# A change to a kernel

A Trainium2 kernel in raw Bass. Each change is traced through the code before it is run; then its result is given, and at the end why.

## The inputs

From the reference program:

~~~python
D_MODEL = 1024
BATCH = 1
SEQ = 256
DEPTH = 2
CONV_CH = D_MODEL // 2
CONV_WIDTH = 31
SB_HEADS = 8
SB_HEAD_DIM = 64
SB_WIDTH = SB_HEADS * SB_HEAD_DIM
Q_BLOCK = 128
EV_IN = 2 * CONV_CH + 3 * SB_WIDTH
EV_OUT_IN = CONV_CH + SB_WIDTH
LRU_WIDTH = D_MODEL
LRU_BLOCKS = 8
LRU_BLOCK_SIZE = LRU_WIDTH // LRU_BLOCKS
LRU_CONV_WIDTH = 4
LRU_C = 8.0
N_GROUPS = 4
EXPERTS_PER_GROUP = 4
N_EXPERTS = N_GROUPS * EXPERTS_PER_GROUP
TOP_K = 2
GROUP_SCORE_K = 2
D_FF_EXPERT = 512
MOE_BLOCK = 128
N_EVEN = (DEPTH + 1) // 2
N_ODD = DEPTH // 2
EPS = 1e-6
HEAD_DIM = 64
D_ATTN = 512
N_ATTN_HEADS = D_ATTN // HEAD_DIM
D_SGU = 512
N_SGU_GROUPS = 4
SGU_GROUP_DIM = D_SGU // N_SGU_GROUPS
CHUNK = 128
D_MIX = D_ATTN + D_SGU
D_IN = 3 * D_ATTN + 2 * D_SGU
D_FF = 2816
DILATED_PATTERNS = ((128, 1), (512, 4), (2048, 16))
ROPE_THETA = 500000.0
ROPE_DIM = HEAD_DIM // 4
NEG_INF = -1e30
_first_inputs = second_inputs
_narrow_inputs = second_inputs
_drawn_inputs = setup_inputs
def setup_inputs(seed=0):
    out = dict(first_inputs(seed))
    for name, value in second_inputs(seed + 1).items():
        if name != "x":
            out[name + "_2"] = value
    return out
def setup_inputs(seed=0):
    import zlib
    import numpy as np
    out = dict(_drawn_inputs(seed))
    spreads = {}
    factors = {'od_rg_b': 8.0, 'od_ig_b': 3.741}
    for name, (base, spread) in spreads.items():
        noise = np.random.default_rng([zlib.crc32(name.encode()), seed]).standard_normal(out[name].shape)
        drawn = base * np.exp(spread * noise) if base else spread * noise
        out[name] = __import__('jax').numpy.asarray(drawn.astype(out[name].dtype))
    for name, factor in factors.items():
        out[name] = (out[name] * factor).astype(out[name].dtype)
    return out
~~~

## The kernel

This version passes the check below. Parts that the changes do not touch are left out, as marked.

~~~python
from contextlib import ExitStack
import numpy as np
import concourse.bass as bass
from concourse import mybir
F32 = mybir.dt.float32
F32R = mybir.dt.float32r
ALU = mybir.AluOpType
ACT = mybir.ActivationFunctionType
X = mybir.AxisListType.X
T = 256
D = 1024
KC = D // 128
NE = 16
DFF = 2816
EPS = 1e-6
CAP = 128
# ... lines 17 to 22 stand in the diff
SHAPES = {
    "x": (1, T, D), "c": (1, D), "mod_w": (2, D, 6 * D), "mod_b": (2, 6 * D),
    "mix_norm_g": (2, D), "ffn_norm_g": (2, D), "ev_in_w": (1, D, 2560), "ev_dw_w": (1, 31, 512),
    "ev_dw_b": (1, 512), "ev_ln_g": (1, 512), "ev_ln_b": (1, 512), "ev_q_g": (1, 64), "ev_k_g": (1, 64),
    "ev_out_w": (1, D, D), "od_in_w": (1, D, 2 * D), "od_conv_w": (1, 4, D), "od_conv_b": (1, D),
    "od_rg_w": (1, 8, 128, 128), "od_rg_b": (1, D), "od_ig_w": (1, 8, 128, 128), "od_ig_b": (1, D),
    "od_lam": (1, D), "od_out_w": (1, D, D), "router_w": (D, NE), "router_b": (NE,),
    "ex_w1": (2, NE, D, 512), "ex_w3": (2, NE, D, 512), "ex_w2": (2, NE, 512, D),
    "norm_ffn1_2": (2, D), "ffn1_w_gate_2": (2, D, DFF), "ffn1_w_up_2": (2, D, DFF),
    "ffn1_w_down_2": (2, DFF, D), "norm_mix_2": (2, D), "w_in_2": (2, D, 2560),
    "sgu_ln_g_2": (2, 512), "sgu_ln_b_2": (2, 512), "sgu_w_2": (2, 4, 128, 128), "sgu_b_2": (2, 4, 128),
    "out_norm_attn_2": (2, 512), "out_norm_sgu_2": (2, 512), "w_out_2": (2, D, D),
    "norm_ffn2_2": (2, D), "ffn2_w_gate_2": (2, D, DFF), "ffn2_w_up_2": (2, D, DFF),
    "ffn2_w_down_2": (2, DFF, D), "final_norm_2": (D,),
}
def constants():
    p = np.arange(128)[:, None]
    f = np.arange(128)[None, :]
    out = {
        "ident": p == f,
        "ones": np.ones((128, 128)),
# ... lines 44 to 49 stand in the diff
    cnt, neg = [], []
    for th in range(2):
        q = th * 128 + p
        k = np.arange(T)[None, :]
        n = (np.abs(q - k) <= 64).astype(np.float32) + ((q - k) % 4 == 0) + ((q - k) % 16 == 0)
        cnt.append(n)
        neg.append(np.where(n > 0, 0.0, NEG))
    out["cnt"] = np.concatenate(cnt, 1)
    out["neg"] = np.concatenate(neg, 1)
    inv = np.float32(500000.0) ** (-np.arange(0, 16, 2, dtype=np.float32) / np.float32(16))
    ang = np.concatenate([(th * 128 + p).astype(np.float32) * inv[None, :] for th in range(2)], 1)
    out["cos"] = np.cos(ang.astype(np.float32))
    out["sin"] = np.sin(ang.astype(np.float32))
    i = np.arange(4)[:, None]
    j = np.arange(4)[None, :]
    out["first"] = np.broadcast_to((j < i).astype(np.float32).reshape(1, 16), (128, 16))
    out["eps"] = np.full((128, 1), EPS)
    return {n: np.ascontiguousarray(a, dtype=np.float32) for n, a in out.items()}
EVEN_MODS = ((0, 2), (0, 3), (0, 4), (0, 5), (1, 0), (1, 1))
ODD_MODS = ((1, 2), (1, 3), (1, 4), (1, 5))
def weight_plan():
    plan = []
    def by_cols(name, idx, rows, c0, n, split=True):
        kg = min(GRAN // n, rows // 128)
        for r in range(0, rows // 128, kg):
            plan.append(((name, idx, r * 128, c0), split, kg, n))
    def by_rows(name, idx, r0, k):
        kg = min(2, k)
# ... lines 78 to 80 left out
        for half in range(2):
            by_cols("mod_w", (l,), D, v * D + half * 512, 512, False)
    def square(name, idx, c0=0, n=2):
        for half in range(n):
# ... lines 85 to 121 left out
class Queue:
    def __init__(self, name, chained):
        self.name, self.chained = name, chained
        self.items, self.sem, self.n, self.last = [], None, 0, None
    def stage(self, sem):
        self.sem, self.n = sem, 0
    def add(self, fn, waits, signal=True, chain=None):
        waits = list(waits)
        if (self.chained if chain is None else chain) and self.last is not None:
            waits.append(self.last)
        tok = None
        if signal:
            self.n += 1
            tok = (self.sem, self.n)
            self.last = tok
        self.items.append((fn, waits, self.sem if signal else None, 1))
        return tok
    def enter(self, flag, tok, sem):
        self.items.append(("if", flag, [tok, self.last], None))
        self.kept = (self.sem, self.n, self.last)
        self.sem, self.n, self.last = sem, 0, None
    def leave(self):
        self.items.append((None, [self.last], None, 0))
        self.items.append(("end", None, None, None))
        self.sem, self.n, self.last = self.kept
    def add_dma(self, fn, waits, sem, value):
        self.items.append((fn, list(waits), sem, 16))
        return (sem, value)
    def emit(self, eng):
        self.run(eng, iter(self.items), {})
    def run(self, eng, items, seen):
        def wait(waits):
            for w in waits:
# ... lines 155 to 160 left out
        for item in items:
# ... lines 162 to 169 left out
            fn, waits, sem, inc = item
            wait(waits)
            if fn is None:
                continue
            ins = fn(eng)
            if sem is not None:
                ins.then_inc(sem, inc)
class Bank:
    def __init__(self, t):
# ... lines 179 to 185 stand in the diff
        base = [(nc.sbuf_base + 63) // 64 * 64]
        def sb(name, *shape, dt=F32, at=None):
            where = base[0] if at is None else at
            t = nc.alloc_sbuf_tensor_at(name, [128, *shape], dt, offset=where)
            if at is None:
                base[0] += (4 * int(np.prod(shape)) + 63) // 64 * 64
            return t
        def sem(name):
            return ctx.enter_context(nc.semaphore(name))
        PE, AC, VE, PO, SP = Queue("pe", False), Queue("act", True), Queue("dve", True), Queue("pool", True), Queue("sp", False)
        def stage(name):
            MARKS.append((name, PE.mm))
            for q in (PE, AC, VE, PO):
                q.stage(sem(f"s_{q.name}_{name}"))
        PE.mm = PE.inside = 0
        def pe(fn, *w, sig=False):
            PE.mm += PE.inside == 0
            return PE.add(fn, w, signal=sig)
# ... lines 204 to 207 left out
        def po(fn, *w):
            return PO.add(fn, w)
        def mm(o, lhsT, rhs, start, stop, *w, sig=False):
            return pe(lambda e: e.matmul(o, lhsT, rhs, start=start, stop=stop, skip_group_check=True), *w, sig=sig)
# ... lines 212 to 215 left out
        def tr(o, i, *w, sig=False):
            return pe(lambda e: e.transpose(o, i, ident), *w, sig=sig)
        def act(o, i, func, *w, **kw):
            return ac(lambda e: e.activation(o, i, func, **kw), *w)
        def tt(o, a, b, op, *w, chain=None):
            return ve(lambda e: e.tensor_tensor(o, a, b, op), *w, chain=chain)
        def ts(o, a, s1, s2, op0, op1, *w, chain=None):
            if s2 is None:
                return ve(lambda e: e.tensor_scalar(o, a, s1, None, op0), *w, chain=chain)
            return ve(lambda e: e.tensor_scalar(o, a, s1, s2, op0, op1), *w, chain=chain)
        def stt(o, a, s, b, op0, op1, *w, chain=None):
            return ve(lambda e: e.scalar_tensor_tensor(out=o, in0=a, scalar=s, in1=b, op0=op0, op1=op1), *w, chain=chain)
        def red(o, i, op, *w):
            return ve(lambda e: e.tensor_reduce(o, i, X, op), *w)
        def recip(o, i, *w):
            return ve(lambda e: e.reciprocal(o, i), *w)
        def vcopy(o, i, *w):
            return ve(lambda e: e.tensor_copy(o, i), *w)
        def bc(ap, n, axis=1):
            a = ap.unsqueeze(axis)
            shape = list(a.shape)
            shape[axis] = n
            return a.to_broadcast(shape)
        consts = {n: a.shape[1] for n, a in constants().items()}
        cst = sb("cst", sum(consts.values()))
        C, at = {}, 0
# ... lines 242 to 244 left out
        ident, ones = C["ident"], C["ones"]
        eps = C["eps"]
        xres = sb("xres", 2, D)
        hT = [sb(f"hT{i}", KC, T, dt=F32R) for i in "hl"]
        at = base[0]
# ... lines 250 to 254 left out
        rows = sb("rows", 4, 128)
        cols = sb("cols", 4, 128)
        crow = sb("crow", 128)
        identr = sb("identr", 128, dt=F32R)
# ... lines 259 to 263 left out
        small = sb("small", 512)
# ... lines 265 to 278 left out
        raws = [(sb(f"raw{i}", GRAN), sem(f"s_raw{i}")) for i in range(NRAW)]
        pairs = [[sb(f"pair{i}{n}", GRAN, dt=F32R) for n in "hl"] for i in range(NPAIR)]
        assert base[0] <= nc.sbuf_usable_end, base[0]
        banks = [Bank(ctx.enter_context(nc.psum_tensor(f"bank{i}", [128, 512], F32))) for i in range(8)]
        def region(at, *shape):
            n = int(np.prod(shape))
            a = arena[:, at:at + n]
            if len(shape) == 1:
                return a
            names = "abcd"[:len(shape)]
# ... lines 289 to 295 stand in the diff
                n = src.shape[0]
                AC.add_dma(lambda e, at=at, n=n, src=src: e.dma_start(rows[at:at + n, k, :], src), [], s_rows, 0)
                row_tile.n += 16
                at += n
            return at
        row_tile.n = 0
        def flat(name):
            a = A[name]
            k = len(a.shape)
            if k == 1:
                return a.rearrange("(k p) -> k p", p=128)
# ... lines 307 to 315 stand in the diff
                                       "norm_ffn1_2", "norm_mix_2", "sgu_b_2", "out_norm_attn_2")])
        n3 = row_tile(3, [flat(n) for n in ("out_norm_sgu_2", "norm_ffn2_2")])
        t_rows = (s_rows, row_tile.n)
        t_x = AC.add_dma(lambda e: e.dma_start(xres[:, :, :], A["x"].rearrange("a (t p) d -> p (a t) d", p=128)),
                         [], s_x, 16)
        nbc = 0
        for dst, src in ((qkg[:, 0, :], A["ev_q_g"][0, :]), (qkg[:, 1, :], A["ev_k_g"][0, :]),
                         (rb[:, :], A["router_b"])):
            AC.add_dma(lambda e, dst=dst, src=src: e.dma_start(dst, src.partition_broadcast(128)), [], s_bc, 0)
            nbc += 16
        AC.add_dma(lambda e: e.dma_start(rw[:, :, :], A["router_w"].rearrange("(k p) n -> p k n", p=128)),
                   [], s_bc, 0)
        t_bc = (s_bc, nbc + 16)
        plan = weight_plan()
        grans = [Granule() for _ in plan]
        at_raw, at_pair, at_take = [0], [0], [0]
        pair_of, raw_free = [], []
        def source(key):
            name, idx, r0, c0 = key
# ... lines 335 to 340 left out
        def issue():
# ... lines 342 to 349 left out
            key, split, k, n = plan[i]
# ... lines 351 to 354 left out
            else:
                name, idx, r0, c0 = key
# ... lines 357 to 371 left out
        def convert():
# ... lines 373 to 377 left out
            if m >= NPAIR:
                w = grans[splits[m - NPAIR]].free
                if w is None:
                    return False
            _, _, k, n = plan[i]
            t = raws[i % NRAW][0][:, 0:k * n]
            hi, lo = (p[:, 0:k * n] for p in pairs[m % NPAIR])
            a = ac(lambda e: e.activation(hi, t, ACT.Copy), grans[i].raw, *w)
            cut = int(k * n * share[0]) // 128 * 128
            v = [tt(lo[:, cut:], t[:, cut:], hi[:, cut:].bitcast(F32), ALU.subtract, a)]
            if cut:
                v.append(po(lambda e: e.tensor_tensor(lo[:, 0:cut], t[:, 0:cut], hi[:, 0:cut].bitcast(F32), ALU.subtract), a))
            grans[i].tok = v
            grans[i].views = [shape_of(p, k, n) for p in pairs[m % NPAIR]]
            raw_free[i] = v
            at_pair[0] += 1
            return True
# ... lines 395 to 402 stand in the diff
            g = grans[i]
            g.split, g.k, g.n = plan[i][1:]
            if not g.split:
                g.tok, g.views = [g.raw], [shape_of(raws[i % NRAW][0], g.k, g.n)]
            def release(tok):
                g.free = [tok]
                if not g.split:
# ... lines 410 to 419 stand in the diff
            i = turns.get(key, 0)
            turns[key] = i + 1
            return banks[among[i % len(among)]]
        def take(b):
            w, b.free = b.free, []
            return w
        def free(b, *toks):
            b.free = b.free + [t for t in toks if t is not None]
        def pair(t, *idx):
            return [x[idx] for x in t]
        def tok_major(src, name, idx, c0, bs, *waits, rows=D):
            ws = [take(b) for b in bs]
            K = rows // 128
            for r, g in weight(name, idx, rows, c0, 512):
                for th, b in enumerate(bs):
                    for c in range(g.k):
                        t = mm3(b.t[:, :], [x[:, r + c, th * 128:(th + 1) * 128] for x in src],
                                [x[:, c, :] for x in g.views], r + c == 0, r + c == K - 1,
                                *g.tok, *waits, *ws[th], sig=c == g.k - 1)
                    bs[th].done = t
                g.release(t)
            return [b.done for b in bs]
        def chan_major(src, name, idx, c0, n, bs, *waits):
            ws = [take(b) for b in bs]
            for r, g in weight(name, idx, D, c0, n):
                for f in range(n // 128):
                    o = bs[f // 2].t[:, (f % 2) * T:(f % 2 + 1) * T]
                    for c in range(g.k):
                        t = mm3(o, [x[:, c, f * 128:(f + 1) * 128] for x in g.views], [x[:, r + c, :] for x in src],
                                r + c == 0 and f % 2 == 0, r + c == KC - 1,
                                *g.tok, *waits, *ws[f // 2], sig=c == g.k - 1)
                    bs[f // 2].done = t
                g.release(t)
            return [b.done for b in bs]
        def split(dst, src, *w):
            a = act(dst[0], src, ACT.Copy, *w)
# ... lines 456 to 463 stand in the diff
            for th in range(2):
# ... lines 465 to 478 stand in the diff
                    a = act(hi, b.t[:, 0:T], ACT.Copy, t, *waits, *state.get("hT_free", []), scale=scale[:, c:c + 1])
                    e = stt(lo, b.t[:, 0:T], scale[:, c:c + 1], hi.bitcast(F32), ALU.mult, ALU.subtract, a)
                elif c % 2:
                    e = act(o, b.t[:, 0:T], ACT.Identity, t, *waits, scale=scale[:, c:c + 1], bias=shift[:, c:c + 1])
                else:
                    e = ts(o, b.t[:, 0:T], scale[:, c:c + 1], shift[:, c:c + 1], ALU.mult, ALU.add, t, *waits)
                    e0 = e
                free(b, e)
                if pairs and shift is not None and c % 4 == 3:
                    h4 = slice(c - 3, c + 1)
                    e = split(pair(hT, slice(None), h4), hf[:, h4, :], e, e0, *state.get("hT_free", []))
            state["arena"] = t
            state["hT"] = [e] if pairs else [e, e0]
# ... lines 492 to 505 stand in the diff
        c_dw = cols[:, 1, 0:124].rearrange("p (t k) -> p t k", k=4)
        c_dwb = cols[:, 1, 124:128]
        c2, at2 = {}, 0
        for n, w in (("ln_g", 4), ("ln_b", 4), ("cw", 32), ("cb", 8), ("rgb", 8), ("igb", 8), ("lam", 8),
                     ("ffn1", 16), ("mix", 16), ("sgub", 8), ("attn", 8)):
# ... lines 511 to 523 stand in the diff
                self.todo = [(l, v, half) for l, v in vectors for half in range(2)]
                self.bs, self.n, self.turns, self.tok = bs, 0, None, {}
            def turn(self):
                if self.turns is None:
                    return
                l, v, half, b, a, row, slot = self.turns
                self.turns = None
                for f in range(4):
                    t = pe(lambda e, f=f: e.transpose(b.t[:, f:f + 1], row[0:1, f * 128:(f + 1) * 128], ident[0:1, 0:1]),
# ... lines 533 to 535 left out
                o = modc[:, l, k, 4 * half:4 * half + 4]
                t = tt(o, b.t[:, 0:4], c_modb[:, l, v, 4 * half:4 * half + 4], ALU.add, t, t_cols)
                free(b, t)
                if v in (1, 4):
                    g = (c_mix if v == 1 else c_ffn)[:, l, 4 * half:4 * half + 4]
# ... lines 541 to 543 left out
            def half(self):
                l, v, half = self.todo.pop(0)
# ... lines 546 to 574 left out
            def fill(self, n):
                for _ in range(min(n, len(self.todo))):
                    self.half()
            def finish(self):
                self.fill(99)
                self.turn()
        gn = [0, 0]
        def residual(name, idx, gate, *waits):
            done = []
            for nh in range(2):
                bs = [bank(4, 5, 6, 7) for _ in range(2)]
                tb = tok_major(catT, name, idx, nh * 512, bs, *waits)
                for th in range(2):
                    b, t = bs[th], tb[th]
                    o = xres[:, th, nh * 512:(nh + 1) * 512]
                    if gate is None:
                        t2 = tt(o, b.t[:, :], o, ALU.add, t)
                        free(b, t2)
                    else:
                        tmp = acc[:, th, nh * 512:(nh + 1) * 512]
                        t2 = tt(tmp, b.t[:, :], gate[:, nh * 512:(nh + 1) * 512], ALU.mult, t)
                        free(b, t2)
                        t2 = tt(o, o, tmp, ALU.add)
# ... lines 598 to 601 left out
        class Feed:
            def __init__(self):
                self.pending, self.n, self.last_u = None, 0, {}
            def down(self):
                w2, us, buf, nf, first, last, evac = self.pending
                self.pending = None
                name, idx, r0 = w2
# ... lines 609 to 623 left out
            def group(self, w1, w3, w2, c0, nf, first, last, evac):
# ... lines 625 to 629 left out
                t3 = chan_major(hT, *w3, c0, nf * 128, b3)
# ... lines 631 to 643 left out
            def finish(self):
                self.down()
        feed = Feed()
        def moe(l, k):
# ... lines 648 to 723 left out
            bA, bB, bC, bD = banks[0:4]
# ... lines 725 to 734 left out
            def gather(p, half, bs):
                g = G[p % 2]
                for i, b in enumerate(bs):
# ... lines 738 to 748 left out
                    a = act(hi, bv, ACT.Copy, t, *(state.get("hT_free", []) if p == 0 else []))
# ... lines 750 to 752 left out
            def turn_hot(e):
                b = bB
                w = take(b)
                g, gt = G[e // 2 % 2][:, :, e % 2 * CAP:(e % 2 + 1) * CAP], GT[e % 3]
                for th in range(2):
                    mm(b.t[0:CAP, 256:258], g[:, th, :], gr[:, th, e, :], th == 0, th == 1, t_gr, got["G", e // 2], *w)
                for th in range(2):
                    t = pe(lambda q, th=th: q.transpose(b.t[0:CAP, th * 128:(th + 1) * 128].bitcast(F32R), g[:, th, :],
                                                        identr[:, :]), *w, t_idr, sig=True)
                got["turned", e] = t
                a = act(gt[0:CAP, :, :].rearrange("p a b -> p (a b)"), b.t[0:CAP, 0:256], ACT.Copy, t,
                        got.get(("scattered", e - 3)))
# ... lines 765 to 773 stand in the diff
                    g.release(t)
                return t
            def turn_hidden(e):
                w = take(bA)
                uf = got["uf", e][0]
                for f in range(4):
                    t = pe(lambda q, f=f: q.transpose(bA.t[:, f * CAP:(f + 1) * CAP], uf[0:CAP, f * 128:(f + 1) * 128],
                                                      ident[0:CAP, 0:CAP]), *w, got["uf", e][1], sig=f == 3)
                hi, lo = (x[:, :, :].rearrange("p f c -> p (f c)") for x in ug)
                a = act(hi, bA.t[:, 0:4 * CAP], ACT.Copy, t, *(state["cat_free"] if e == 0 else []))
# ... lines 784 to 786 left out
            def down(e):
                ws = [take(bC), take(bD)]
                for r in (0, 2):
                    g = take_weight("ex_w2", (l, e), r * 128, 0)
# ... lines 791 to 804 left out
            def scatter(e):
                for i in range(4):
                    th, nh = i // 2, i % 2
                    b = banks[4 + i]
                    w = take(b) if e == 0 else []
                    gt = GT[e % 3][0:CAP, th, :]
                    for n in range(2):
                        t = mm(b.t[:, :], gt, yg[n][0:CAP, nh * 512:(nh + 1) * 512], e == 0 and n == 0, e == NE - 1 and n == 1,
# ... lines 813 to 815 left out
            one_hot(0)
            gather(0, 0, (bC, bD))
            gather(0, 1, (bA, bB))
            turn_hot(0)
            for e in range(NE):
# ... lines 821 to 833 stand in the diff
                if e + 1 < NE:
                    turn_hot(e + 1)
                if e:
                    scatter(e - 1)
                down(e)
            scatter(NE - 1)
            state["hT_free"] = [t3]
            state["cat_free"] = [got["scattered", NE - 1]]
            for i in range(4):
                th, nh = i // 2, i % 2
                b = banks[4 + i]
                o, x = acc[:, th, nh * 512:(nh + 1) * 512], xres[:, th, nh * 512:(nh + 1) * 512]
# ... lines 846 to 853 left out
        def overflow(l, gate_row, late, t_flag):
            f1 = flag[0:1, 0:1]
            s_w = [sem(f"s_over_w{l}{i}") for i in range(4)]
            PE.inside = 1
            for q in (PE, AC, VE):
                q.enter(f1, t_flag, sem(f"s_over_{q.name}{l}"))
# ... lines 860 to 915 left out
        mods = Mods(((0, 0), (0, 1)), (banks[0], banks[1]))
# ... lines 917 to 941 left out
        def taps():
            for k in range(31):
                for c in range(4):
                    if k == 0:
                        cur[c] = ts(u[:, c, :], upad[:, c, 0:T], c_dw[:, 0, c:c + 1], c_dwb[:, c:c + 1], ALU.mult, ALU.add,
                                    t_u, t_pad, t_cols, chain=False)
# ... lines 948 to 955 left out
        mods = Mods(EVEN_MODS, (banks[6], banks[7]))
        conv(5)
        tq = {}
        for n, (name, dst) in enumerate((("q", qs), ("k", ks), ("v", vs))):
            bs = [bank(0, 1, 2, 3) for _ in range(2)]
# ... lines 961 to 1051 left out
        for ch in range(4):
# ... lines 1053 to 1055 left out
            c0 = (ch % 2) * T
# ... lines 1057 to 1064 left out
            if ch % 2:
# ... lines 1066 to 1068 left out
                t_o = tt(lo, bv, hi.bitcast(F32), ALU.subtract, a)
# ... lines 1070 to 1102 left out
        if stop not in ("even", "moe0"):
# ... lines 1104 to 1127 left out
            for half in range(2):
                bs = [bank(4, 5, 6, 7) for _ in range(2)]
# ... lines 1130 to 1147 left out
            for half in range(2):
                bs = [bank(4, 5, 6, 7) for _ in range(2)]
                tb = chan_major(hT, "od_in_w", (0,), half * 512, 512, bs)
                for i, b in enumerate(bs):
                    ch = half * 4 + 2 * i
# ... lines 1153 to 1155 left out
            mods = Mods(ODD_MODS, (banks[6], banks[7]))
            txc = [split(pair(catT, slice(None), slice(4 * i, 4 * i + 4)), xc[:, 4 * i:4 * i + 4, :], cur[4 * i + 3],
                         *state["cat_free"]) for i in range(2)]
            g = take_weight("gates")
            for ch in range(8):
                for n, (dst, bias) in enumerate(((rr, "rgb"), (ii, "igb"))):
                    b = bank(0, 1, 2, 3)
                    t = mm3(b.t[:, 0:T], [x[:, 8 * n + ch, :] for x in g.views], [x[:, ch, :] for x in catT], True, True,
                            *g.tok, txc[ch // 4], *take(b), sig=True)
                    a = act(dst[:, ch, :], b.t[:, 0:T], ACT.Sigmoid, t, bias=c2[bias][:, ch:ch + 1])
# ... lines 1166 to 1175 stand in the diff
                ts(xb8[:, h4, :], tn[:, h4, :], 1.0, None, ALU.add, None, t_a)
# ... lines 1177 to 1182 stand in the diff
                    ve(lambda e, ch=ch: e.tensor_tensor_scan(tn[:, ch, :], rr[:, ch, :], ii[:, ch, :], 0.0, ALU.mult, ALU.add))
# ... lines 1184 to 1189 stand in the diff
        if stop not in ("even", "moe0", "odd"):
            moe(1, 1)
        def mixer2(l):
            u_ = region(0, 2, 512)
            g_ = region(1024, 2, 512)
# ... lines 1195 to 1199 left out
            Px = region(7168, 4, 512)
            PT = region(9216, 4, 512)
            o_ = region(11264, 2, 512)
            lng, lnb = acc[:, 0, 0:512], acc[:, 0, 512:1024]
            wsT = acc[:, 1, 0:512].rearrange("p (g t) -> p g t", g=4)
            wsr = acc[:, 1, 512:1024].rearrange("p (g t) -> p g t", g=4)
            s_l = sem(f"s_sgu{l}")
            wx = [*state["x"], state["arena"]]
            AC.add_dma(lambda e: e.dma_start(lng, A["sgu_ln_g_2"][l, :].partition_broadcast(128)), wx, s_l, 0)
            AC.add_dma(lambda e: e.dma_start(lnb, A["sgu_ln_b_2"][l, :].partition_broadcast(128)), wx, s_l, 0)
            AC.add_dma(lambda e: e.dma_start(wsr, A["sgu_w_2"][l].rearrange("g t s -> t g s")), wx, s_l, 0)
            t_l = (s_l, 48)
# ... lines 1212 to 1218 stand in the diff
                    free(bs[th], tq[n, th])
                state["hT_free"] = [tb[1]]
            proj(0, q, ACT.Copy)
            proj(1, k, ACT.Copy)
            proj(2, v, ACT.Copy)
            b = bank(4, 5, 6, 7)
            w = take(b)
            for g in range(4):
                t = tr(b.t[:, g * 128:(g + 1) * 128], wsr[:, g, :], t_l, *w, sig=True)
            t_ws = act(wsT, b.t[:, :].rearrange("p (g t) -> p g t", g=4), ACT.Copy, t)
            free(b, t_ws)
            cs = [bc(C[n].rearrange("p (t f) -> p t f", t=2), 8, 2) for n in ("cos", "sin")]
            tT = {}
            for n, dst, dT in ((0, q, qT), (1, k, kT)):
# ... lines 1233 to 1241 left out
                for pr in range(2):
                    b = bank(0, 1, 2, 3)
                    w = take(b)
                    for a2 in range(2):
                        for th in range(2):
                            c = pr * 2 + a2
                            tp = tr(b.t[:, a2 * T + th * 128:a2 * T + (th + 1) * 128],
                                    dst[:, th, c * 128:(c + 1) * 128], t, *w, sig=True)
                    tp = act(dT[:, pr * 2:pr * 2 + 2, :], b.t[:, :].rearrange("p (a n) -> p a n", a=2), ACT.Copy, tp)
                    free(b, tp)
            t_qk = tp
            nm, den = small[:, 64:80], small[:, 80:96]
            jobs = [(th, par, j) for th in range(2) for par in range(2) for j in range(2)]
            tz = {}
# ... lines 1256 to 1262 stand in the diff
                           m == 0, m == 1, t_qk, *w, sig=m == 1)
                tz[n] = (b, t)
            tp_ = {}
            def soft(n):
                th, par, j = jobs[n]
                b, t = tz[n]
                P = Px[:, n % 4, :].rearrange("p (m k) -> p m k", m=2)
                neg = bc(C["neg"][:, th * T:(th + 1) * T], 2)
                cnt = bc(C["cnt"][:, th * T:(th + 1) * T], 2)
                t = stt(P, b.t[:, :].rearrange("p (m k) -> p m k", m=2), 0.125, neg, ALU.mult, ALU.add, t, tt4.get(n % 4))
# ... lines 1273 to 1275 left out
                for m in range(2):
                    t = act(P[:, m, :], P[:, m, :], ACT.Exp, t, bias=nn[:, m:m + 1])
                tp_[n] = (t, P, cnt)
            def weigh(n):
                t, P, cnt = tp_[n]
                t = tt(P, P, cnt, ALU.mult, t)
                red(den[:, 2 * n:2 * n + 2], P, ALU.add)
# ... lines 1283 to 1288 stand in the diff
                w = take(b)
                P = Px[:, n % 4, :]
                for i in range(4):
                    t = tr(b.t[:, i * 128:(i + 1) * 128], P[:, i * 128:(i + 1) * 128], tp_[n], *w, sig=True)
                tt4[n % 4] = t
                t = act(PT[:, n % 4, :], b.t[:, :], ACT.Copy, t, tpv.get(n % 4))
# ... lines 1295 to 1298 left out
            def pv(n):
                th, par, j = jobs[n]
                b = ob[th]
                w = take(b) if firsts[th] else []
                for m in range(2):
                    h = 2 * (2 * j + m) + par
                    for kb in range(2):
                        i = m * 2 + kb
                        t = mm(b.t[:, h * 64:(h + 1) * 64], PT[:, n % 4, i * 128:(i + 1) * 128], v[:, kb, h * 64:(h + 1) * 64],
                               firsts[th], kb == 1, tpt[n], tq[2, 1], *w, sig=i == 3)
# ... lines 1309 to 1323 stand in the diff
            turnP(7)
            pv(6)
            pv(7)
            t_den = recip(den, den)
            for th in range(2):
                for par in range(2):
                    o4 = o_[:, th, :].rearrange("p (c two d) -> p c two d", two=2, d=64)[:, :, par, :]
                    b4 = ob[th].t[:, :].rearrange("p (c two d) -> p c two d", two=2, d=64)[:, :, par, :]
                    dd = den[:, 8 * th + 4 * par:8 * th + 4 * par + 4]
# ... lines 1333 to 1369 stand in the diff
                b = bank(0, 1, 2, 3)
                w = take(b)
                cc = c % 4
                for th in range(2):
                    tp = tr(b.t[:, th * 128:(th + 1) * 128], src[:, th, cc * 128:(cc + 1) * 128], t, *w,
                            sig=th == 1)
                g = col[:, l * 4 + cc:l * 4 + cc + 1]
                hi, lo = pair(catT, slice(None), c)
                a = act(hi, b.t[:, 0:T], ACT.Copy, tp, *state["cat_free"], scale=g)
                e = stt(lo, b.t[:, 0:T], g, hi.bitcast(F32), ALU.mult, ALU.subtract, a)
# ... lines 1380 to 1383 left out
        if stop is None or stop not in order:
            c_f1 = c2["ffn1"].rearrange("p (l k) -> p l k", l=2)
            c_f2 = c2["ffn2"].rearrange("p (l k) -> p l k", l=2)
# ... lines 1387 to 1404 left out
        s_out, s_fin = sem("s_out"), sem("s_fin")
        dst = out.rearrange("a (t p) d -> p (a t) d", p=128)
        if stop is not None:
            SP.add_dma(lambda e: e.dma_start(dst, xres[:, :, :]), state["x"], s_out, 16)
            SP.items.append((None, [(s_out, 16)], None, 0))
        else:
            fin = region(0, D)
            td = AC.add_dma(lambda e: e.dma_start(fin, A["final_norm_2"].partition_broadcast(128)),
                            [state["arena"]], s_fin, 16)
            xn = region(12288, 2, D)
            for th in range(2):
                t = act(xn[:, th, :], xres[:, th, :], ACT.Square, *state["x"], state["arena"],
                        accum_out=small[:, th:th + 1])
            t = rstd(0, 2, D, t)
            for th in range(2):
                t = stt(xn[:, th, :], xres[:, th, :], small[:, 2 + th:3 + th], fin, ALU.mult, ALU.mult, td)
                SP.add_dma(lambda e, th=th: e.dma_start(dst[:, th, :], xn[:, th, :]), [t], s_out, 16)
            SP.items.append((None, [(s_out, 32)], None, 0))
        block = ctx.enter_context(nc.Block())
        @block.sync
        def _(eng):
            SP.emit(eng)
        @block.gpsimd
        def _(eng):
            PO.emit(eng)
        @block.scalar
        def _(eng):
            AC.emit(eng)
        @block.vector
        def _(eng):
            VE.emit(eng)
        @block.tensor
        def _(eng):
            PE.emit(eng)
def build(nc, stop=None):
    A = {}
    for n, shape in SHAPES.items():
        A[n] = nc.dram_tensor(f"in_{n}", shape, F32, kind="ExternalInput").ap()
    k = constants()
    width = sum(a.shape[1] for a in k.values())
    A["constants"] = nc.dram_tensor("in_constants", (128, width), F32, kind="ExternalInput").ap()
# ... lines 1446 to 1456 left out
~~~

## The check

Each version is built for the chip and then run in the instruction-level simulator with its race detector on. The run must end, and the outputs must be finite and agree with the reference within bounds. A version can fail by a data race, a semaphore race, a deadlock, NaN or inf, wrong values, a read of memory that it has not written, or a refusal by the build. The simulator fills memory that was never written with NaN and refuses most reads of bytes that still belong to an earlier tile.

## Change 1, to the kernel above

~~~diff
--- before.py
+++ after.py
@@ -17,6 +17,7 @@
 NRAW = 3
 MARKS = []
 SHARE = 0.25
+MIX_AT = (1, 3, 5, 7)
 NPAIR = 3
 GRAN = 2048
 NEG = -1e30
@@ -44,6 +45,7 @@
         "ntri": -(p >= f).astype(np.float32),
         "nones": -np.ones((128, 128)),
         "below": p < f,
+        "minushalf": np.full((128, 16), -0.5),
         "iota": np.broadcast_to(f, (128, 128)),
         "negdiag": np.where(p < f, 0.0, NEG),
     }
@@ -179,7 +181,7 @@
         self.t, self.free = t, []
 class Granule:
     def __init__(self):
-        self.free = None
+        self.free = self.raw = self.tok = None
 def program(nc, A, out, stop=None):
     ctx = ExitStack()
     with ctx:
@@ -289,7 +291,11 @@
             return a.rearrange(f"p ({' '.join(names)}) -> p {' '.join(names)}", **dict(zip(names, shape)))
         s_cst, s_x, s_rows, s_bc = sem("s_cst"), sem("s_x"), sem("s_rows"), sem("s_bc")
         s_g = [sem("s_g0"), sem("s_g1")]
-        t_cst = AC.add_dma(lambda e: e.dma_start(cst[:, :], A["constants"]), [], s_cst, 16)
+        crow8 = crow[0:8, :]
+        s_c = sem("s_c")
+        t_c0 = AC.add_dma(lambda e: e.dma_start(crow8, A["c"].rearrange("a (k p) -> (a k) p", p=128)), [], s_c, 16)
+        t_id = AC.add_dma(lambda e: e.dma_start(cst[:, 0:128], A["constants"][:, 0:128]), [], s_c, 32)
+        t_cst = AC.add_dma(lambda e: e.dma_start(cst[:, 128:], A["constants"][:, 128:]), [], s_cst, 16)
         def row_tile(k, parts):
             at = 0
             for src in parts:
@@ -307,9 +313,6 @@
             if k == 2:
                 return a.rearrange("a (k p) -> (a k) p", p=128)
             return a.rearrange("a b (k p) -> (a b k) p", p=128)
-        crow8 = crow[0:8, :]
-        AC.add_dma(lambda e: e.dma_start(crow8, flat("c")), [], s_rows, 0)
-        row_tile.n += 16
         row_tile(0, [flat(n) for n in ("mix_norm_g", "ffn_norm_g", "mod_b")])
         row_tile(1, [flat(n) for n in ("ev_dw_w", "ev_dw_b")])
         row_tile(2, [flat(n) for n in ("ev_ln_g", "ev_ln_b", "od_conv_w", "od_conv_b", "od_rg_b", "od_ig_b", "od_lam",
@@ -395,8 +398,9 @@
         def advance():
             while issue() or convert():
                 pass
-        def take_weight(*key):
-            advance()
+        def take_weight(*key, ahead=True):
+            if ahead or grans[at_take[0]].raw is None or (plan[at_take[0]][1] and grans[at_take[0]].tok is None):
+                advance()
             i = at_take[0]
             assert plan[i][0] == key, (plan[i][0], key)
             at_take[0] += 1
@@ -410,10 +414,10 @@
                     raw_free[i] = [tok]
             g.release = release
             return g
-        def weight(name, idx, rows, c0, n):
+        def weight(name, idx, rows, c0, n, hold=False):
             kg = min(GRAN // n, rows // 128)
             for r in range(0, rows // 128, kg):
-                yield r, take_weight(name, idx, r * 128, c0)
+                yield r, take_weight(name, idx, r * 128, c0, ahead=not (hold and r + kg == rows // 128))
         turns = {}
         def bank(*among):
             key = among
@@ -456,8 +460,9 @@
             return tt(dst[1], src, dst[0].bitcast(F32), ALU.subtract, a)
         state = {"x": [t_x, t_x], "hT": None, "cat": []}
         def rstd(at, n, of, *w):
-            a = act(small[:, at:at + n], small[:, at:at + n], ACT.Sqrt, *w, scale=1.0 / of, bias=eps)
-            return recip(small[:, at + n:at + 2 * n], small[:, at:at + n], a)
+            t = ts(small[:, at:at + n], small[:, at:at + n], 1.0 / of, EPS, ALU.mult, ALU.add, *w)
+            return po(lambda e: e.tensor_tensor(small[:, at + n:at + 2 * n], small[:, at:at + n], C["minushalf"][:, 0:n],
+                                                ALU.pow), t, t_cst)
         def norm_T(scale, shift, *waits, pairs=True):
             xn = region(12288, 2, D)
             tl = []
@@ -465,14 +470,17 @@
                 tl.append(act(xn[:, th, :], xres[:, th, :], ACT.Square, *state["x"], state["arena"],
                               accum_out=small[:, th:th + 1]))
             r = rstd(0, 2, D, tl[-1])
-            ts_ = [ts(xn[:, 0, :], xres[:, 0, :], small[:, 2:3], None, ALU.mult, None, r),
-                   act(xn[:, 1, :], xres[:, 1, :], ACT.Copy, r, scale=small[:, 3:4])]
+            ts_ = {}
+            for half in range(2):
+                h5 = slice(512 * half, 512 * half + 512)
+                ts_[0, half] = ts(xn[:, 0, h5], xres[:, 0, h5], small[:, 2:3], None, ALU.mult, None, r)
+                ts_[1, half] = act(xn[:, 1, h5], xres[:, 1, h5], ACT.Copy, r, scale=small[:, 3:4])
             hf = region(10240, KC, T)
             for c in range(KC):
                 b = bank(0, 1, 2, 3)
                 w = take(b)
                 for th in range(2):
-                    t = tr(b.t[:, th * 128:(th + 1) * 128], xn[:, th, c * 128:(c + 1) * 128], *w, ts_[th], sig=th == 1)
+                    t = tr(b.t[:, th * 128:(th + 1) * 128], xn[:, th, c * 128:(c + 1) * 128], *w, ts_[th, c // 4], sig=th == 1)
                 o = hf[:, c, :]
                 if shift is None:
                     hi, lo = pair(hT, slice(None), c)
@@ -492,14 +500,6 @@
             return [e]
         stage("pre")
         state["arena"] = None
-        t_cols = []
-        for k in range(4):
-            n = (128, 128, 120, n3)[k]
-            b = bank(0, 1, 2, 3)
-            t = pe(lambda e, b=b, k=k, n=n: e.transpose(b.t[:, 0:n], rows[0:n, k, :], ident[0:n, 0:n]),
-                   t_rows, t_cst, *take(b), sig=True)
-            t_cols = vcopy(cols[:, k, 0:n], b.t[:, 0:n], t)
-            free(b, t_cols)
         c_mix = cols[:, 0, 0:16].rearrange("p (l k) -> p l k", l=2)
         c_ffn = cols[:, 0, 16:32].rearrange("p (l k) -> p l k", l=2)
         c_modb = cols[:, 0, 32:128].rearrange("p (l v k) -> p l v k", l=2, v=6)
@@ -511,13 +511,21 @@
             c2[n] = cols[:, 2, at2:at2 + w]
             at2 += w
         c2["sgu"], c2["ffn2"] = cols[:, 3, 0:8], cols[:, 3, 8:24]
-        t_idr = vcopy(identr[:, :], ident, t_cst)
-        t = act(crow8, crow8, ACT.Silu, t_rows)
+        t_idr = vcopy(identr[:, :], ident, t_id)
+        t = act(crow8, crow8, ACT.Silu, t_id)
         b = bank(0, 1, 2, 3)
-        t = pe(lambda e, b=b: e.transpose(b.t[:, 0:8], crow8, ident[0:8, 0:8]), t, *take(b), sig=True)
+        t = pe(lambda e, b=b: e.transpose(b.t[:, 0:8], crow8, ident[0:8, 0:8]), t, t_id, *take(b), sig=True)
         t_cond = vcopy(condT[:, :], b.t[:, 0:8], t)
         free(b, t_cond)
         t_cbc = vcopy(cbc[:, :, :], bc(condT[:, :], 128, 2), t_cond)
+        t_cols = []
+        for k in range(4):
+            n = (128, 128, 120, n3)[k]
+            b = bank(0, 1, 2, 3)
+            t = pe(lambda e, b=b, k=k, n=n: e.transpose(b.t[:, 0:n], rows[0:n, k, :], ident[0:n, 0:n]),
+                   t_rows, t_cst, *take(b), sig=True)
+            t_cols = vcopy(cols[:, k, 0:n], b.t[:, 0:n], t)
+            free(b, t_cols)
         mrow = acc[:, 0, :].rearrange("p (a n) -> p a n", a=2)
         class Mods:
             def __init__(self, vectors, bs):
@@ -765,9 +773,9 @@
                 v = red(gg[0:CAP, e:e + 1], b.t[0:CAP, 256:258], ALU.add, a)
                 free(b, v)
                 got["GT", e], got["gg", e] = a, v
-            def rows_times(name, e, b, *waits):
+            def rows_times(name, e, b, *waits, hold=False):
                 w = take(b)
-                for r, g in weight(name, (l, e), D, 0, 512):
+                for r, g in weight(name, (l, e), D, 0, 512, hold):
                     for c in range(g.k):
                         t = mm3(b.t[0:CAP, :], [x[:, r + c, e % 2 * CAP:(e % 2 + 1) * CAP] for x in xg[e // 2 % 2]], [x[:, c, :] for x in g.views],
                                 r + c == 0, r + c == KC - 1, *g.tok, *waits, *w, sig=c == g.k - 1)
@@ -821,13 +829,14 @@
                 if e % 2 == 0 and e + 2 < NE:
                     one_hot(e // 2 + 1)
                 t1 = rows_times("ex_w1", e, bA, got["x", e // 2])
-                t3 = rows_times("ex_w3", e, bB)
+                t3 = rows_times("ex_w3", e, bB, hold=True)
                 uf = region(13056, 512)
                 a = act(uf[0:CAP, :], bA.t[0:CAP, :], ACT.Silu, t1, t3)
                 free(bA, a)
                 v = tt(uf[0:CAP, :], uf[0:CAP, :], bB.t[0:CAP, :], ALU.mult, a, t3)
                 free(bB, v)
                 got["uf", e] = (uf, v)
+                advance()
                 if e // 2 + 1 < NE // 2:
                     gather(e // 2 + 1, e % 2, (bC, bD))
                 turn_hidden(e)
@@ -1166,10 +1175,11 @@
                     free(b, a)
             g.release(t)
             t_xc = t
-            mods.finish()
+            mods.fill(2)
             for half in range(2):
                 h4 = slice(half * 4, half * 4 + 4)
                 t = tt(rr[:, h4, :], rr[:, h4, :], bc(c8[:, h4], T, 2), ALU.mult, a, t_c8)
+                mods.fill(1)
                 act(tn[:, h4, :], rr[:, h4, :], ACT.Tanh, t, scale=-1.0)
                 t_a = act(rr[:, h4, :], rr[:, h4, :], ACT.Exp)
                 xb8 = xb[:, :, 0:T]
@@ -1177,6 +1187,7 @@
                 recip(xb8[:, h4, :], xb8[:, h4, :])
                 t = tt(tn[:, h4, :], tn[:, h4, :], xb8[:, h4, :], ALU.mult)
                 t_s = act(tn[:, h4, :], tn[:, h4, :], ACT.Sqrt, t, scale=2.0)
+                mods.fill(1)
                 tt(ii[:, h4, :], ii[:, h4, :], xc[:, h4, :], ALU.mult)
                 tt(ii[:, h4, :], ii[:, h4, :], tn[:, h4, :], ALU.mult, t_s)
                 for ch in range(half * 4, half * 4 + 4):
@@ -1184,6 +1195,7 @@
                 t = tt(gy[:, h4, :], gy[:, h4, :], tn[:, h4, :], ALU.mult)
                 t = split(pair(catT, slice(None), h4), gy[:, h4, :], t, t_xc)
             state["arena"] = t
+            mods.finish()
             residual("od_out_w", (0,), gbc[:, 0, :], t, mods.tok[1, 2])
             norm_T(modc[:, 1, 3, :], modc[:, 1, 2, :], pairs=False)
             stage("moe1")
@@ -1212,7 +1224,7 @@
             tq = {}
             small_at = 64
             def proj(n, dst, func):
-                bs = [bank(4, 5, 6, 7) for _ in range(2)]
+                bs = [bank(2, 3) for _ in range(2)]
                 tb = tok_major(hT, "w_in_2", (l,), n * 512, bs, *state["hT"])
                 for th in range(2):
                     tq[n, th] = act(dst[:, th, :], bs[th].t[:, :], func, tb[th], state["arena"])
@@ -1256,7 +1268,7 @@
             def scores(n):
                 th, par, j = jobs[n]
                 r = slice(64 * par, 64 * par + 64)
-                b = bank(0, 1, 2, 3)
+                b = bank(0, 1)
                 w = take(b)
                 for m in range(2):
                     t = mm(b.t[:, m * T:(m + 1) * T], qT[r, 2 * j + m, th * 128:(th + 1) * 128], kT[r, 2 * j + m, :],
@@ -1283,6 +1295,32 @@
                 tp_[n] = t
             tt4 = {}
             tpt = {}
+            sq2 = region(11264, 2, 512)
+            def norm_g():
+                red(small[:, 96:98], g_, ALU.add, tq[4, 1])
+                ts(small[:, 96:98], small[:, 96:98], -1.0 / 512, None, ALU.mult, None)
+                for th in range(2):
+                    t = ts(g_[:, th, :], g_[:, th, :], small[:, 96 + th:97 + th], None, ALU.add, None)
+                for th in range(2):
+                    t = act(sq2[:, th, :], g_[:, th, :], ACT.Square, t, accum_out=small[:, 100 + th:101 + th])
+                t = rstd(100, 2, 512, t)
+                for th in range(2):
+                    ts(g_[:, th, :], g_[:, th, :], small[:, 102 + th:103 + th], None, ALU.mult, None, t)
+                tt(g_, g_, bc(lng, 2), ALU.mult, t_l)
+                return tt(g_, g_, bc(lnb, 2), ALU.add)
+            def spatial(t_g):
+                for th in range(2):
+                    b = bank(2, 3)
+                    w = take(b)
+                    for g in range(4):
+                        t = mm(b.t[:, g * 128:(g + 1) * 128], wsT[:, g, :], g_[:, th, g * 128:(g + 1) * 128], g == 0, g == 3,
+                               t_g, t_ws, *w, sig=g == 3)
+                    for g in range(4):
+                        s_ = slice(g * 128, (g + 1) * 128)
+                        t2 = stt(u_[:, th, s_], b.t[:, s_], c2["sgub"][:, l * 4 + g:l * 4 + g + 1], u_[:, th, s_],
+                                 ALU.add, ALU.mult, t)
+                    free(b, t2)
+                return t2
             ob = [banks[4], banks[5]]
             def turnP(n):
                 b = bank(6, 7)
@@ -1309,15 +1347,23 @@
                         firsts[th] = False
                 tpv[n % 4] = t
                 tpv[th, "all"] = t
-            for n in range(4):
+            for n in range(2):
                 scores(n)
             for n in range(8):
+                if n == MIX_AT[0]:
+                    proj(3, u_, ACT.Gelu)
+                if n == MIX_AT[1]:
+                    proj(4, g_, ACT.Gelu)
+                if n == MIX_AT[2]:
+                    t_g = norm_g()
+                if n == MIX_AT[3]:
+                    t2 = spatial(t_g)
                 soft(n)
                 if n >= 1:
                     weigh(n - 1)
                     turnP(n - 1)
-                    if n - 1 + 4 < 8:
-                        scores(n - 1 + 4)
+                if n + 2 < 8:
+                    scores(n + 2)
                 if n >= 2:
                     pv(n - 2)
             weigh(7)
@@ -1333,37 +1379,12 @@
                     t = tt(o4, b4, bc(dd, 64, 2), ALU.mult, t_den, tpv[th, "all"])
                 free(ob[th], t)
             t_o = t
-            proj(3, u_, ACT.Gelu)
-            proj(4, g_, ACT.Gelu)
-            red(small[:, 96:98], g_, ALU.add, tq[4, 1])
-            ts(small[:, 96:98], small[:, 96:98], -1.0 / 512, None, ALU.mult, None)
             for th in range(2):
-                t = ts(g_[:, th, :], g_[:, th, :], small[:, 96 + th:97 + th], None, ALU.add, None)
-            for th in range(2):
-                t = act(Px[:, th, :], g_[:, th, :], ACT.Square, t, tt4[3], tt4[2], tt4[1], tt4[0],
-                        accum_out=small[:, 100 + th:101 + th])
-            t = rstd(100, 2, 512, t)
-            for th in range(2):
-                ts(g_[:, th, :], g_[:, th, :], small[:, 102 + th:103 + th], None, ALU.mult, None)
-            tt(g_, g_, bc(lng, 2), ALU.mult, t_l)
-            t_g = tt(g_, g_, bc(lnb, 2), ALU.add)
-            for th in range(2):
-                b = bank(4, 5, 6, 7)
-                w = take(b)
-                for g in range(4):
-                    t = mm(b.t[:, g * 128:(g + 1) * 128], wsT[:, g, :], g_[:, th, g * 128:(g + 1) * 128], g == 0, g == 3,
-                           t_g, t_ws, *w, sig=g == 3)
-                for g in range(4):
-                    s_ = slice(g * 128, (g + 1) * 128)
-                    t2 = stt(u_[:, th, s_], b.t[:, s_], c2["sgub"][:, l * 4 + g:l * 4 + g + 1], u_[:, th, s_],
-                             ALU.add, ALU.mult, t)
-                free(b, t2)
-            for th in range(2):
-                act(Px[:, th, :], o_[:, th, :], ACT.Square, t_o, accum_out=small[:, 104 + th:105 + th])
+                act(Px[:, th, :], o_[:, th, :], ACT.Square, t_o, *tt4.values(), accum_out=small[:, 104 + th:105 + th])
                 t = act(Px[:, 2 + th, :], u_[:, th, :], ACT.Square, t2, accum_out=small[:, 106 + th:107 + th])
             t = rstd(104, 4, 512, t)
             for th in range(2):
-                ts(o_[:, th, :], o_[:, th, :], small[:, 108 + th:109 + th], None, ALU.mult, None)
+                ts(o_[:, th, :], o_[:, th, :], small[:, 108 + th:109 + th], None, ALU.mult, None, t)
                 t = ts(u_[:, th, :], u_[:, th, :], small[:, 110 + th:111 + th], None, ALU.mult, None)
             for c in range(8):
                 src, col = (o_, c2["attn"]) if c < 4 else (u_, c2["sgu"])
~~~

### Trace

1. The diff, in order.
   - `MIX_AT` is new. `constants()` gains `minushalf`, 16 columns, 64 bytes per partition.
   - `Granule` gains `raw` and `tok` defaults.
   - The load of `c` and of `cst` moves to semaphores `s_c` and `s_cst`. `c` leaves `s_rows`.
   - `take_weight` and `weight` gain `ahead` and `hold`.
   - `rstd` moves from ScalarE Sqrt plus VectorE reciprocal to VectorE `ts` plus a Pool `pow`, writing `small[:, at + n:at + 2 * n]`.
   - `norm_T` splits its scaled copies into halves. The `cols` transposes move after the condition vector.
   - `rows_times` gets `hold`, with an `advance()` after `got["uf", e]`.
   - `mods.fill` calls are spread through the odd mixer, and `mods.finish()` moves later.
   - `mixer2`: `proj` uses banks 2 and 3, `scores` banks 0 and 1. `norm_g`, `spatial` and `sq2` (region 11264) are new, interleaved with the softmax jobs. Three `ts` or `act` calls change their waits.

2. Initial loads. Can a wait on `s_c` be met by a partial count? Two DMAs share `s_c`, each adding 16, and every printed consumer waits `t_id`, value 32. The Trainium skill's DMA page warns that DMAs sharing a semaphore mix their partial counts, so 16 would prove nothing. `t_c0` has no printed reader, and 32 is the full total. `s_rows` lost one DMA and `row_tile.n` lost its 16, so those agree. Closed.

3. `ident` and the split constant load. `t_cst` no longer covers columns 0 to 127. The `cols` transposes wait `t_rows, t_cst` and what `take(b)` gives, do not name `t_id`, but read `ident`. On PE the `crow8` transpose stands ahead of them and waits `t_id`; that in-order wait holds back everything behind it. `identr` waits `t_id` itself. `ident` is the first dictionary entry, 128 wide, so it owns 0:128. Closed for the printed readers.

4. Granule hold. With `GRAN` 2048 and n 512, `kg` is 4, so D gives r = 0 and 4. The last piece, r = 4, has `ahead=False`, yet `advance()` still runs if its `raw` is None or its split `tok` is None. A piece cannot be used before conversion was queued, and the added `advance()` after the `ex_w3` product restores lookahead. `convert` supplies `tok` as a list, and the new default only makes the test valid. Closed.

5. Bank rotation in `mixer2`. `scores(0)` and `scores(1)` take banks 0 and 1. At n=0, `soft(0)` precedes `scores(2)` on bank 0. At n=3 the pair is `soft(3)` then `scores(5)` on bank 1. At n=5 `scores(7)` is last, and n=6 issues none. The freeing lines in `soft` are omitted. `proj(3)` at n=1 and `proj(4)` at n=3 use 2 and 3, each copied out before its `free`; `spatial` takes 2 and 3 at n=7. `ob` holds 4 and 5, and `turnP` uses 6 and 7. No live bank is shared.

6. `sq2` occupies the same region as `o_`. Does a Square write collide with the result write? `norm_g` runs at n=5; its Squares are waited by the `ts` inside `rstd` on VectorE. The `o4` writes are later on the chained VectorE queue, so they follow. `norm_g` itself passes `t` to its first scaling `ts`, and statistics slots 96 to 103 are apart from `den` at 80:96. Closed.

7. Modulation work. `fill(2)`, then one and one per half, may leave items for `finish()`. `finish()` precedes `residual`, which reads `mods.tok[1, 2]`. The subsequent `norm_T` rstd includes a VectorE `ts` after the `modc` additions; its Pool token thereby covers them. Closed.

8. The new `rstd`. Operands: both inputs and the output are SBUF fp32, so Pool has no PSUM access here; `minushalf` is loaded under `t_cst`, which is waited. The Pool instruction waits `t`, the VectorE `ts`. What changed is the engine of the final write: formerly `recip` was on VectorE, so its chain ordered every later VectorE reader. Now only the returned Pool token does so. Each printed caller needs that token.

9. Callers, one at a time. `norm_T`: all halves wait `r`. `norm_g`: the first `ts` waits `t`; the second is chained after it. The output norms: `rstd(104, 4, 512, t)` writes 108:112, the first `ts` now waits `t`, and the later ones are chained. These are covered.

10. The last caller, final normalisation, is unchanged by the diff: `t = rstd(0, 2, D, t)`, then `t = stt(xn[:, th, :], xres[:, th, :], small[:, 2 + th:3 + th], fin, ALU.mult, ALU.mult, td)`. For th=0 the listed wait is `td`, the `final_norm_2` DMA at `s_fin` 16. Does something else carry the Pool token? `Queue.add` appends `self.last` of the VectorE queue, namely the `ts` that writes `small[:, 0:2]`. That instruction comes before the Pool `pow`, not after it. `td` was issued on the ACT queue and depends on `state["arena"]`, with no link to this Pool `pow`. The returned `t` is overwritten unused.

11. So Pool writes `small[:, 2:4]` after the VectorE `ts`, while the VectorE `stt` may start after that same `ts` and reads `small[:, 2:3]`. For th=1 the chain adds only the first `stt`, so `small[:, 3:4]` is equally unordered. The Trainium skill's overview states that engines are independent and synchronise only through semaphores; no wait on the Pool semaphore exists here. The old bytes in 2:4 are those of an earlier norm, finite, so a late `pow` would give stale scales rather than NaN. `stop` None takes this branch.

12. Remaining risk. Other `rstd` callers may lie in omitted lines, which are not judged. Space grows by 64 bytes for the constant table; the full total cannot be formed from the printed lines. The Pool `pow` has no printed rule against it, and the Trainium skill does not say.

13. Weighing. The printed places in steps 2 to 7 are closed by named waits. The unordered Pool write and VectorE read in the final norm exists on every schedule, since no semaphore path joins them, and a race detector should report it before any comparison of values. Wrong values are the secondary outcome. The forecast is a data race on `small[:, 2:4]`.

Verdict before the run: it fails with a data race (chance of passing: 4 in 100).

### Result

The version failed with a data race.

~~~text
RaceCondition: Single-core race (core 0)
WRITE(small_69) without proper synchronization with prior op READ(small_69) which is DVE instruction #1352, but this WRITE is only synchronized with DVE instructions through #1351.
Prior Instruction I-10928 : DVE TensorScalarPtr wait:S[s_dve_end]>=1 out=[dt.float32@arena_71_set+12288:[[14336, 128], [1, 1024]]] in=[dt.float32@xres_50_set:[[2048, 128], [1, 1024]], dt.float32@small_69_set+2:[[512, 128], [1, 1]], dt.float32@arena_71_set:[[14336, 128], [1, 1024]]] op0=AluOpType.mult reverse0=False op1=AluOpType.mult reverse1=False apply_transpose=False is_tensor_scalar_addr=False is_scalar_tensor_tensor=True is_tensor_tensor_scan=False negate_second_output=False  update:S[s_dve_end]++1
Current Instruction I-2662 :  PL TensorTensor wait:S[s_pool_ffb1]>=32 out=[dt.float32@small_69_set+2:[[512, 128], [1, 2]]] in=[dt.float32@small_69_set:[[512, 128], [1, 2]], dt.float32@cst_49_set+640:[[1985, 128], [1, 2]]] op=AluOpType.pow  update:S[s_pool_end]++1
~~~

## Trying a fix

Steps 10 and 11 found it. The prior READ, DVE #1352, is the first final-norm `stt` on `small_69_set+2`; the current WRITE is the Pool `pow`, synchronized only through #1351. The repair must make that `stt` wait for the token `rstd` returned.

~~~diff
--- before.py
+++ after.py
@@ -1439,5 +1439,5 @@
             t = rstd(0, 2, D, t)
             for th in range(2):
-                t = stt(xn[:, th, :], xres[:, th, :], small[:, 2 + th:3 + th], fin, ALU.mult, ALU.mult, td)
+                t = stt(xn[:, th, :], xres[:, th, :], small[:, 2 + th:3 + th], fin, ALU.mult, ALU.mult, t, td)
                 SP.add_dma(lambda e, th=th: e.dma_start(dst[:, th, :], xn[:, th, :]), [t], s_out, 16)
             SP.items.append((None, [(s_out, 32)], None, 0))
~~~

At th=0, `t` is still the Pool token, so the first `stt` starts after `pow` has written both scales. At th=1, `t` is the first `stt`, already in the VectorE chain, so `small[:, 3:4]` is ordered too. Pool waits only for the earlier `ts`, so no cycle arises. The reported pair stands in the last stage, `end`, which suggests that earlier stages raised no race; a hidden value fault or a race in left-out lines remains a small risk. Chance of passing: 93 in 100.

The patched version passed the check.

The pass confirms the missing wait; the patched version was not run on a chip. The patch cures the fault: the first `stt` now waits for the `pow`, and the second follows it in the chain. "Pool waits only for the earlier `ts`" is false: `pow` also has `t_cst` and the chained `wait:S[s_pool_ffb1]>=32`. No cycle follows.

## Why change 1 failed

The deciding rule is the one that step 11 names: engines run independently and synchronise only through semaphores. Before the change `rstd` ended in `recip`, a VectorE instruction, so that queue's own chain protected the final scaling although the returned token was dropped. A chip would be exposed too, since VectorE may scale rows by bytes an earlier norm left.

The trace in hindsight. Steps 10 and 11 decided it, and they hold. The message names only the first `stt`; the same exposure of `small[:, 3:4]` in the second follows from the code.

Step 1 has two slips. `cst` was already on `s_cst`; only its first 128 columns move, to `s_c`. In `mixer2` four `ts` or `act` calls change their waits, not three, since the Square of `g_` also drops its `tt4` tokens now that it writes `sq2`.

Step 4 leans on left-out lines of `issue` and `convert`, and step 5 on left-out freeing lines in `soft`, so step 13 claims too much when it says that named waits close the places in steps 2 to 7. The patched version, which differs from the failing one by one added wait, settles for this check step 12's doubts about space, the Pool `pow` and other `rstd` callers. It does not settle them for a chip.

To carry over. When a helper's last write moves to another engine, go through every caller, including those the diff leaves alone, and check that each first reader is ordered after that write, by the returned token or by a wait on something that itself follows the write, since the old engine's queue chain no longer covers it.
